# A change to a kernel

A Trainium2 kernel in raw Bass for eight cores. Each change is traced through the code before it is run; then its result is given, and at the end why.

## The inputs

From the reference program:

~~~python
D_MODEL = 2048
BATCH = 1
SEQ = 256
DEPTH = 1
HEAD_DIM = 128
MIX_WIDTH = D_MODEL
DIFF_WIDTH = MIX_WIDTH // 4
DIL_WIDTH = MIX_WIDTH - DIFF_WIDTH
N_DIL_HEADS = DIL_WIDTH // HEAD_DIM
DIL_CONFIGS = ((128, 1), (512, 4), (2048, 16))
DIL_BLOCK = 64
DIFF_QK_DIM = 64
DIFF_V_DIM = 2 * DIFF_QK_DIM
N_DIFF_HEADS = DIFF_WIDTH // DIFF_V_DIM
DIFF_QK_WIDTH = N_DIFF_HEADS * 2 * DIFF_QK_DIM
IN_WIDTH = 3 * DIL_WIDTH + 2 * DIFF_QK_WIDTH + DIFF_WIDTH
Q_BLOCK = 128
ROPE_THETA = 500000.0
ROPE_FRACTION = 4
PEER_HEADS = 8
PEER_N_KEYS = 128
PEER_N_EXPERTS = PEER_N_KEYS * PEER_N_KEYS
PEER_KEY_DIM = 256
PEER_TOPK = 16
PEER_TOKEN_BLOCK = 64
LN_EPS = 1e-5
NEG_BIG = -1e30
DEEPNORM_ALPHA = (2.0 * DEPTH) ** 0.25
DEEPNORM_BETA = (8.0 * DEPTH) ** -0.25
kernel_name = "hybrid_dilated_diffattn_peer_encoder_layer"
_drawn_inputs = setup_inputs
def setup_inputs(seed: int = 0) -> dict:
    key = jax.random.key(seed)
    ks = jax.random.split(key, 20)
    f32 = jnp.float32
    def nrm(k, shape, scale):
        return jax.random.normal(k, shape, f32) * scale
    col_scale = jnp.concatenate([
        jnp.ones((2 * DIL_WIDTH,), f32), jnp.full((DIL_WIDTH,), DEEPNORM_BETA, f32),
        jnp.ones((2 * DIFF_QK_WIDTH,), f32), jnp.full((DIFF_WIDTH,), DEEPNORM_BETA, f32)])
    return {
        "x": nrm(ks[0], (BATCH, SEQ, D_MODEL), 1.0),
        "ln_emb_g": 1.0 + nrm(ks[1], (D_MODEL,), 0.02),
        "ln_emb_b": nrm(ks[2], (D_MODEL,), 0.02),
        "w_in": nrm(ks[3], (DEPTH, D_MODEL, IN_WIDTH), D_MODEL ** -0.5) * col_scale,
        "dil_norm_g": 1.0 + nrm(ks[4], (DEPTH, HEAD_DIM), 0.02),
        "lambda_q1": nrm(ks[5], (DEPTH, DIFF_QK_DIM), 0.1),
        "lambda_k1": nrm(ks[6], (DEPTH, DIFF_QK_DIM), 0.1),
        "lambda_q2": nrm(ks[7], (DEPTH, DIFF_QK_DIM), 0.1),
        "lambda_k2": nrm(ks[8], (DEPTH, DIFF_QK_DIM), 0.1),
        "subln_g": 1.0 + nrm(ks[9], (DEPTH, DIFF_V_DIM), 0.02),
        "w_out": nrm(ks[10], (DEPTH, MIX_WIDTH, D_MODEL), MIX_WIDTH ** -0.5 * DEEPNORM_BETA),
        "ln1_g": 1.0 + nrm(ks[11], (DEPTH, D_MODEL), 0.02),
        "ln1_b": nrm(ks[12], (DEPTH, D_MODEL), 0.02),
        "peer_w_query": nrm(ks[13], (DEPTH, D_MODEL, PEER_HEADS * PEER_KEY_DIM), D_MODEL ** -0.5),
        "peer_sub_keys": nrm(ks[14], (DEPTH, PEER_HEADS, 2, PEER_N_KEYS, PEER_KEY_DIM // 2), (PEER_KEY_DIM // 2) ** -0.5),
        "peer_u": nrm(ks[15], (DEPTH, PEER_N_EXPERTS, D_MODEL), D_MODEL ** -0.5),
        "peer_v": nrm(ks[16], (DEPTH, PEER_N_EXPERTS, D_MODEL), DEEPNORM_BETA),
        "ln2_g": 1.0 + nrm(ks[17], (DEPTH, D_MODEL), 0.02),
        "ln2_b": nrm(ks[18], (DEPTH, D_MODEL), 0.02),
    }
def setup_inputs(seed=0):
    import zlib
    import numpy as np
    out = dict(_drawn_inputs(seed))
    spreads = {}
    factors = {'lambda_q1': 8.0, 'subln_g': 3.18, 'ln2_g': 2.822, 'ln2_b': 2.841}
    for name, (base, spread) in spreads.items():
        noise = np.random.default_rng([zlib.crc32(name.encode()), seed]).standard_normal(out[name].shape)
        drawn = base * np.exp(spread * noise) if base else spread * noise
        out[name] = __import__('jax').numpy.asarray(drawn.astype(out[name].dtype))
    for name, factor in factors.items():
        out[name] = (out[name] * factor).astype(out[name].dtype)
    return out
~~~

## The kernel

This version passes the check below. Parts that the changes do not touch are left out, as marked.

~~~python
import math
import numpy as np
import concourse.bass as bass
from concourse import mybir
from concourse.alu_op_type import AluOpType as ALU
F32 = mybir.dt.float32
U32 = mybir.dt.uint32
I32 = mybir.dt.int32
ACT = mybir.ActivationFunctionType
AX_X = mybir.AxisListType.X
CORES = 8
P = 128
D = 2048
S = 256
OWN = S // CORES
T = S // P
KT = D // P
N = P // OWN
W = D // N
PER = W // P
DH = 128
DIL_HEADS = 12
DIFF_HEADS = 4
HEADS = DIL_HEADS + DIFF_HEADS
GROUPS = HEADS // N
DIFF_DQ = 64
ROPE_THETA = 500000.0
HALF_DIL = DH // 4 // 2
HALF_DIFF = DIFF_DQ // 4 // 2
ROPE_W = 2 * HALF_DIL + 2 * HALF_DIFF
ROT = 2 * HALF_DIL
REST = DH - ROT
MAP_ROT, MAP_REST = ROT // 2, REST // 2
HEADS_ROT = PER * ROT
DIL_CONFIGS = ((128, 1), (512, 4), (2048, 16))
PEER_HEADS = 8
N_KEYS = 128
TOPK = 16
UNITS = PEER_HEADS // N
PICKS = UNITS * TOPK
LN_EPS = 1e-5
ALPHA = 2.0 ** 0.25
LAM_INIT = 0.8 - 0.6 * math.exp(-0.0)
LOWEST = -3.0e38
HALVES = 2
HALF_W = W // HALVES
HALF_D = D // HALVES
assert MAP_ROT == 2 * HALF_DIFF and HEADS_ROT == P and DIFF_HEADS == N and GROUPS == PER
TILES = KT
ROT_TILES = D * HEADS * ROT // (P * D)
QUERY_TILES = TILES // GROUPS
KTS = KT // QUERY_TILES
BLOCK = 32
BLOCKS = REST // BLOCK
KEY_TILES = N * BLOCKS * BLOCK // P
BATCHES = GROUPS + 1
Q0 = ROT_TILES
FRONT = ROT_TILES + QUERY_TILES
GROUP = QUERY_TILES + KEY_TILES
V0 = Q0 + GROUPS * GROUP
O0, E0 = V0 + TILES, V0 + 2 * TILES
Z_AHEAD = 3
SLOTS = 16
C_ROPE = 0
C_ROPEQ = C_ROPE + T * ROPE_W
C_IOTA = C_ROPEQ + ROPE_W
C_CHUNK = C_IOTA + TOPK
C_GAIN = C_CHUNK + N
C_BIAS = C_GAIN + KT
C_END = C_BIAS + KT
def row_group(n, block):
    return block + (block >= n)
def rot_tile(i):
    return 2 * i
def tile_of(n, r):
    return n - (n > r)
def core_order(core):
    return (np.arange(S) + OWN * core) % S
def shape_mask(core):
    pos = core_order(core)
    q, k = pos[:OWN, None], pos[None, :]
    count = np.zeros((OWN, S), np.int64)
    for window, dilation in DIL_CONFIGS:
        near = np.abs(q // dilation - k // dilation) <= window // (2 * dilation)
        count += near & (q % dilation == k % dilation)
    return np.where(count > 0, np.log(np.maximum(count, 1)), -1e30).astype(np.float32)
def shape_constants(core):
# ... lines 88 to 98 left out
    c[:, C_ROPEQ:C_IOTA] = np.tile(rope[:OWN], (N, 1))
# ... lines 100 to 103 left out
    def __init__(self, eng, sem):
        self.eng, self.sem, self.n = eng, sem, 0
    def step(self, ins):
        ins.then_inc(self.sem, 1)
        self.n += 1
        return self.n
    def done(self, ins):
        self.eng.wait_ge(self.sem, self.step(ins))
def encoder_layer(nc, x, constants, log_counts, w_k_rot, w_k, w_q, w_v, w_out, w_query, head_rows, ln_gains,
                  keys_t, peer_u, peer_v, out):
    KB = 1024
    at = [16512]
    def take(name, shape, dt=F32):
        size = 4 * int(np.prod(shape[1:]))
        t = nc.alloc_sbuf_tensor_at(name, shape, dt, offset=at[0])
        at[0] += size + -size % 32
        return t
    def over(name, shape, offset, dt=F32):
        return nc.alloc_sbuf_tensor_at(name, shape, dt, offset=offset)
    cst = take("cst", [P, C_END])
    made = take("made", [P, 3, P])
# ... lines 125 to 147 left out
    HT = at[0]
    hT = take("hT", [P, KT, S])
    QW = at[0]
    qw = take("qw", [P, D])
    qwT_even = take("qwT_even", [P, KT, P])
    STAGE = at[0]
    qwT_odd = take("qwT_odd", [P, KT, P])
    SMALL = at[0]
    kT = take("kT", [P, GROUPS, S])
    probs = take("probs", [P, BATCHES, S])
    OWN_ROWS = at[0]
    h1T = take("h1T", [P, PER, P])
    at[0] += -at[0] % 64
    RING = at[0]
# ... lines 162 to 186 left out
    PICK, KEYS = HT - 16 * KB, HT - 8 * KB
    at[0] = PICK
# ... lines 189 to 193 left out
    pick_pos = take("pick_pos", [P, UNITS, TOPK], U32)
    pick_ij = take("pick_ij", [P, UNITS, 2, TOPK], U32)
    pick_ijf = take("pick_ijf", [P, UNITS, 2, TOPK])
    pick_eq = take("pick_eq", [P, 2, TOPK, TOPK])
    pick_n = take("pick_n", [P, UNITS, 2, TOPK])
    pick_id = take("pick_id", [P, UNITS, TOPK])
    pick_row = take("pick_row", [P, PICKS], U32)
    gate_e = take("gate_e", [P, PICKS])
    gate_s = take("gate_s", [P, 2, UNITS])
    gate = take("gate", [P, PICKS])
    pre = take("pre", [P, PICKS])
    acts = take("acts", [P, PICKS])
    coef = take("coef", [P, PICKS])
    wide_spread = take("wide_spread", [P, N, 6])
    wide_stats = take("wide_stats", [P, 6])
    last_spread = take("last_spread", [P, N, HALVES * 6])
    last_stats = take("last_stats", [P, HALVES, 6])
    half_id = take("half_id", [P, HALVES])
    half_row = take("half_row", [P, HALVES], U32)
    eps = take("eps", [P, 1])
    assert at[0] <= KEYS
    keysT = over("keysT", [P, 2 * PEER_HEADS, N_KEYS], KEYS)
    spread_coef = over("spread_coef", [P, PICKS, OWN], KEYS)
    FREE_SLOTS = (QW + 8 * KB - HT) // (4 * D)
    ROW_SLOTS = FREE_SLOTS + SLOTS
    ALL_TILES = E0 + TILES
    LAST_TILES = ALL_TILES - SLOTS
    rows = [over(f"rows{i}", [P, D], HT + i * 4 * D if i < FREE_SLOTS else
                 RING + (LAST_TILES + i - FREE_SLOTS) % SLOTS * 4 * D) for i in range(ROW_SLOTS)]
    bank = [nc.alloc_psum_tensor(f"bank{b}", [P, W], F32) for b in range(8)]
    ident, same, chunkT = (made[:, i, :] for i in range(3))
    sem = nc.alloc_semaphore
    x_in = [sem(f"x_in{t}") for t in range(T)]
    const_in, mask_in, head_row_in, gain_rows_in, keys_in = (sem(n) for n in (
        "const_in", "mask_in", "head_row_in", "gain_rows_in", "keys_in"))
# ... lines 229 to 246 left out
    z_done, z_act, z_dve = sem("z_done"), sem("z_copied_act"), sem("z_copied_dve")
    o_done = sem("o_done")
    o_squares, o_eps, o_root, o_normed, o_turned, o_copied = (sem("o_" + n) for n in (
        "squares", "eps", "root", "normed", "turned", "copied"))
    gain_spread, gain_out = sem("gain_spread"), sem("gain_out")
    residual = sem("residual")
    wide_st, wide_sum, wide_var, wide_root = (sem("wide_" + n) for n in ("stats", "sums", "var", "root"))
    h1_done, h1_turned, h1_copied = sem("h1_done"), sem("h1_turned"), sem("h1_copied")
    e_out, e_turned, e_copied, ks_done, ks_out = (sem("query_" + n) for n in (
        "out", "turned", "copied", "scored", "scores_out"))
    x_spread, x_out = sem("x_spread"), sem("x_out")
    pick_shift, pick_exp, pick_ready = sem("pick_shift"), sem("pick_exp"), sem("pick_ready")
    row_in = [sem(f"row_in{s}") for s in range(ROW_SLOTS)]
    dotted, gelued, coef_ready, row_used = sem("dotted"), sem("gelued"), sem("coef_ready"), sem("row_used")
    half_ready, half_in = sem("half_ready"), [sem(f"half_in{i}") for i in range(HALVES)]
    eps_filled, last_mean = sem("eps_filled"), sem("last_mean")
    final_done, stored = sem("final_done"), sem("stored")
    def load(eng, tile):
        if tile < FRONT:
            i, j = divmod(tile, 2)
            source = w_k_rot[i] if j == 0 else w_q[i]
        elif tile < V0:
            g, j = divmod(tile - Q0, GROUP)
            source = w_q[g * QUERY_TILES + j] if j < QUERY_TILES else w_k[g * KEY_TILES + j - QUERY_TILES]
        else:
            source = next(array[tile - first] for array, first in (
                (w_query, E0), (w_out, O0), (w_v, V0)) if tile >= first)
        return eng.dma_start(slot(tile)[:], source).then_inc(w_in[tile % SLOTS], 16)
    def slot(tile):
        return ring[tile % SLOTS]
    def wait_tile(eng, tile):
        eng.wait_ge(w_in[tile % SLOTS], 16 * (tile // SLOTS + 1))
    def wait_used(eng, tile):
        i, j = divmod(tile, 2)
        if tile < FRONT and j == 0:
            eng.wait_ge(k_used, (i + 1) * (KT // ROT_TILES))
        elif tile < FRONT:
            eng.wait_ge(w_used, i + 1)
        else:
            eng.wait_ge(w_used, tile - ROT_TILES + 1)
    def rot_weights(kt):
        i, part = divmod(kt, KT // ROT_TILES)
        return ring[rot_tile(i)][:, part * HEADS * ROT:(part + 1) * HEADS * ROT]
    def wait_row(eng, g):
        eng.wait_ge(row_in[g % ROW_SLOTS], 16 * (g // ROW_SLOTS + 1))
    WARM_BANK = 5
    H_BANKS = (6, 7)
    K_BANKS, KT_BANKS = (2, 3), (4, 7)
    CONST_BANKS = K_BANKS
    Q_BANKS = (1, 7)
    QW_BANKS = (0, 1, 2, 3)
    TURN_BANKS = (5, 6)
    SCORE_BANK = 4
    P_BANKS = (0, 1)
    def turn_bank(j):
        return bank[H_BANKS[j % 2]][:]
    def query_tile(g, kt):
        return rot_tile(kt // KTS) + 1 if g == 0 else Q0 + g * GROUP + kt // KTS
    def group_of(b):
        return max(b - 1, 0)
    def key_tile(b, t):
        return Q0 + group_of(b) * GROUP + QUERY_TILES + t
    def wait_weighted(eng, b):
        if b == 0:
            eng.wait_ge(qw_done, 1)
        else:
            wait_used(eng, key_tile(b, KEY_TILES - 1))
    def blocks_of(b):
        return {0: (0, 1), 1: (1, 2)}.get(b, (0, 1, 2))
    def maps_of(g):
        return 2 if g == 0 else 1
    def batches_of(g):
        return slice(0, 2) if g == 0 else slice(g + 1, g + 2)
    def query_bank(g):
        return bank[Q_BANKS[0 if g == 0 else 1]]
    def queries_seen(g):
        return 4 + 3 * g
    def rest_turn_bank(g):
        return bank[TURN_BANKS[0]][:, 0:2 * P] if g == 0 else bank[Q_BANKS[1]][:, P:2 * P]
    def rot_turn_bank(g):
        return bank[TURN_BANKS[1]][:, 0:2 * P] if g == 0 else bank[Q_BANKS[1]][:, 2 * P:3 * P]
    def score_bank(b):
        return bank[Q_BANKS[1] if b == BATCHES - 1 else SCORE_BANK][:, 0:S]
    def qwT(b):
        return qwT_odd if b % 2 else qwT_even
    def wide_turn_bank(b, c):
        return bank[TURN_BANKS[(b * N + c) % 2]][:]
    def qwT_part(b, c):
        return (qwT(b)[:, c * PER:(c + 1) * PER, :],
                wide_turn_bank(b, c).rearrange("p (k q) -> p k q", k=PER))
    def wait_qwT(eng, b, c):
        eng.wait_ge(qwT_dve if c % 2 else qwT_act, b * N // 2 + c // 2 + 1)
    ALL, FIRST, LAST = slice(0, GROUPS * P), slice(0, (GROUPS - 1) * P), slice((GROUPS - 1) * P, GROUPS * P)
    def z_bank(d):
        return bank[(2, 3, 5, 4)[d % 4]]
    O_BANKS = (0, 1, 6, 7)
    X_BANKS = (0, 2, 4, 6)
    QUERY_BANK, QUERY_T_BANK, KEY_S_BANK = (3, 4), (5, 6), (7, 1)
    V_BANKS, FILL_BANK = (2, 4), 6
    FILLED_ROWS, FILLERS = 5, 2
    DIL_SCALE, DIFF_SCALE = DH ** -0.5, DIFF_DQ ** -0.5
    def token_rows(n):
        return slice(n * OWN, (n + 1) * OWN)
    with nc.Block() as block:
        @block.sync
        def _(sp):
            x_v = x.rearrange("(t p) d -> p t d", p=P)
            for t in range(T):
                sp.dma_start(h[:, t, :], x_v[:, t, :]).then_inc(x_in[t], 16)
            for tile in range(ALL_TILES):
                if tile >= SLOTS:
                    wait_used(sp, tile - SLOTS)
                load(sp, tile)
                if tile == O0 - 1 + SLOTS:
                    sp.dma_start(keysT[:], keys_t).then_inc(keys_in, 16)
            sp.wait_ge(final_done, 1)
            sp.dma_start(out[:, 0:HALF_W], final[:, 0:HALF_W]).then_inc(stored, 16)
            sp.wait_ge(stored, HALVES * 16)
        @block.gpsimd
        def _(pool):
            nc.gpsimd.memset(one_row[:], 1.0).then_inc(fills, 1)
            nc.gpsimd.iota(places[:, 0, :], pattern=[[-1, P]], base=P, channel_multiplier=1).then_inc(placed, 1)
            nc.gpsimd.iota(places[:, 1, :], pattern=[[1, N], [0, OWN]], base=P, channel_multiplier=-1).then_inc(placed, 1)
            nc.gpsimd.memset(mhalf[:], -0.5).then_inc(fills, 1)
            pool.wait_ge(fills, 2)
            for t in range(T):
                pool.wait_ge(emb_var, t + 1)
                nc.gpsimd.tensor_tensor(rstd[:, t, 1:2], rstd[:, t, 0:1], mhalf[:, 0:1], ALU.pow).then_inc(emb_root, 1)
# ... lines 375 to 380 left out
            for g in range(2 * PICKS):
# ... lines 382 to 387 left out
                if 0 <= last < PICKS:
                    pool.wait_ge(dotted, last + 1)
                elif last >= PICKS:
                    pool.wait_ge(row_used, last - PICKS + 1)
                if g == 2 * PICKS - 1:
                    pool.wait_ge(half_ready, 1)
                    v_halves = peer_v.rearrange("e (h c) -> (e h) c", h=HALVES)
                    for i in range(HALVES):
                        nc.gpsimd.indirect_dma_start(
                            rows[g % ROW_SLOTS][:, i * HALF_D:(i + 1) * HALF_D], None, v_halves,
# ... lines 398 to 403 left out
        def _(act):
            act.dma_start(cst[:], constants).then_inc(const_in, 16)
            act.dma_start(own_mask[:], log_counts).then_inc(mask_in, 16)
            act.dma_start(head_row[:], head_rows).then_inc(head_row_in, 16)
# ... lines 408 to 418 left out
            def with_gain(to, turned, d, bias):
                return nc.scalar.activation(to, turned, ACT.Identity, bias=bias,
                                            scale=cst[:, C_GAIN + d:C_GAIN + d + 1])
            act.wait_ge(const_in, 16)
            for j in range(KT // 2):
                act.wait_ge(h_turned, j + 1)
                for kt in (2 * j, 2 * j + 1):
                    with_gain(hT[:, kt, :], turn_bank(j)[:, kt % 2 * S:(kt % 2 + 1) * S], kt,
                              cst[:, C_BIAS + kt:C_BIAS + kt + 1]).then_inc(h_copied, 1)
            act.wait_ge(h_copied, KT)
            nc.scalar.activation(own[:], hT[:, :, 0:OWN], ACT.Copy, scale=ALPHA).then_inc(own_ready, 1)
            def queries_out(g):
                wait_used(act, query_tile(g, KT - 1))
                r, queries_of = slice(0, P // 2), query_bank(g)
                if g == 0:
                    for to, first, last in ((q_rest[r, 0, 0:80], 0, 80), (q_rest[r, 1, 80:DH], 80, DH)):
                        nc.scalar.activation(to, queries_of[r, first:last], ACT.Copy, scale=DIFF_SCALE).then_inc(q_out_act, 1)
                else:
                    nc.scalar.activation(q_rest[r, 0, :], queries_of[r, 0:DH], ACT.Copy, scale=DIL_SCALE
                                         ).then_inc(q_out_act, 1)
                for n in (0, 1):
                    nc.scalar.copy(q_turned[token_rows(n), :], queries_of[token_rows(n), n * ROT:(n + 1) * ROT]
                                   ).then_inc(q_out_act, 1)
            def queries_copied(g):
                act.wait_ge(q_rest_turned, g + 1)
                nc.scalar.copy(qT_rest[:, batches_of(g), :], rest_turn_bank(g).rearrange("p (b q) -> p b q", q=P)
                               ).then_inc(q_rest_copied, 1)
            def rotated_queries_copied(g):
                act.wait_ge(q_rot_turned, g + 1)
                nc.scalar.copy(qT_rot[:, batches_of(g), :], rot_turn_bank(g).rearrange("p (b q) -> p b q", q=P)
                               ).then_inc(q_rot_copied, 1)
            def qw_out(b):
                wait_weighted(act, b)
                act.wait_ge(qw_turned, b * N)
                for c in range(0, N, 2):
                    nc.scalar.copy(qw[:, c * W:(c + 1) * W], bank[QW_BANKS[c]][:]).then_inc(qw_act, 1)
            def qwT_out(b):
                for c in range(0, N, 2):
                    act.wait_ge(qw_turned, b * N + c + 1)
                    to, turned = qwT_part(b, c)
                    nc.scalar.copy(to, turned).then_inc(qwT_act, 1)
            def exponentials(b):
                act.wait_ge(maxed, b + 1)
                nc.scalar.activation(probs[:, b, :], probs[:, b, :], ACT.Exp, bias=neg_max[:, b:b + 1], scale=-1.0,
                                     accum_out=den[:, b:b + 1]).then_inc(exped, 1)
# ... lines 464 to 495 left out
            def probs_out(part, columns):
                act.wait_ge(p_turned, part + 1)
                nc.scalar.copy(probsT[:, 0, columns], bank[P_BANKS[0]][:, columns]).then_inc(pT_act, 1)
# ... lines 499 to 503 left out
            for d in range(0, KT, 2):
                act.wait_ge(z_done, d + 1)
                if d == 0:
                    act.wait_ge(diff_bias_done, 1)
                with_gain(zT[:, d, P:], z_bank(d)[:, P:], d, cst[:, C_BIAS + d:C_BIAS + d + 1]).then_inc(z_act, 1)
                with_gain(zT[:, d, 0:P], z_bank(d)[:, 0:P], d, diff_bias[:, d:d + 1]).then_inc(z_act, 1)
            for i, b in enumerate(O_BANKS):
# ... lines 511 to 546 left out
            nc.scalar.activation(root_in[:], gate_s[:, 0, 0:1], ACT.Sqrt)
            act.wait_ge(eps_filled, 1)
            act.wait_ge(last_mean, 1)
            nc.scalar.activation(root[:, 0:1], meanvar[:, 0, 1:2], ACT.Sqrt, bias=eps[:]).then_inc(wide_root, 1)
            act.wait_ge(final_done, HALVES)
            act.dma_start(out[:, HALF_W:W], final[:, HALF_W:W]).then_inc(stored, 16)
        @block.vector
        def _(dve):
# ... lines 555 to 557 left out
            n = step_of(nc.vector.tensor_scalar(places_mod[:], places[:], OWN - 1, None, ALU.bitwise_and))
            nc.vector.tensor_scalar(made[:, 0, :], places[:, 0, :], P, None, ALU.is_equal).then_inc(shaped, 1)
            dve.wait_ge(chain.sem, n)
            nc.vector.tensor_scalar(made[:, 1:3, :], places_mod[:], 0, None, ALU.is_equal).then_inc(shaped, 1)
            for t in range(T):
                dve.wait_ge(x_in[t], 16)
                for q in range(4):
                    n = step_of(nc.vector.bn_stats(emb_stats[:, t, q, :], h[:, t, q * 512:(q + 1) * 512]))
                dve.wait_ge(chain.sem, n)
                done(nc.vector.bn_aggr(meanvar[:, t, :], emb_stats[:, t, :, :]))
                nc.vector.tensor_scalar(rstd[:, t, 0:1], meanvar[:, t, 1:2], LN_EPS, None, ALU.add).then_inc(emb_var, 1)
# ... lines 569 to 577 left out
                def sines():
                    step_of(nc.vector.tensor_tensor(tmp1, x1, sin, ALU.mult))
                    done(nc.vector.tensor_tensor(tmp2, x2, sin, ALU.mult))
                def cosines():
                    step_of(nc.vector.tensor_tensor(x1, x1, cos, ALU.mult))
                    done(nc.vector.tensor_tensor(x2, x2, cos, ALU.mult))
                def sums():
                    step_of(nc.vector.tensor_tensor(x1, x1, tmp2, ALU.subtract))
                    ins = nc.vector.tensor_tensor(x2, x2, tmp1, ALU.add)
                    if last is None:
                        step_of(ins)
                    else:
                        ins.then_inc(last, 1)
                return [sines, cosines, sums]
            def key_rotation(first, heads, width, half, tab, tmp):
                v = k_rows[:, :, first:first + heads * width].rearrange("p t (a w) -> p t a w", w=width)
                tabs = cst[:, C_ROPE:C_ROPEQ].rearrange("p (t w) -> p t w", t=T)
                shape = [P, T, heads, half]
                cos, sin = (tabs[:, :, tab + c * half:tab + (c + 1) * half].unsqueeze(2).broadcast_to(shape)
                            for c in range(2))
                tmps = [tmp[:, c, 0:T * heads * half].rearrange("p (t a w) -> p t a w", t=T, a=heads)
                        for c in range(2)]
                return rotation(v[:, :, :, 0:half], v[:, :, :, half:2 * half], cos, sin, *tmps, k_roped)
# ... lines 601 to 613 left out
            def query_rotation(g):
# ... lines 615 to 623 left out
                for stage in rotation(v[:, :, 0:half], v[:, :, half:width], cos, sin, *tmp):
                    stage()
                dve.wait_ge(chain.sem, chain.n)
                for m in range(maps):
                    part = slice(m * width, (m + 1) * width)
# ... lines 629 to 634 left out
            def qw_out(b):
                wait_weighted(dve, b)
                dve.wait_ge(qw_turned, b * N)
                for c in range(1, N, 2):
                    nc.vector.tensor_copy(qw[:, c * W:(c + 1) * W], bank[QW_BANKS[c]][:]).then_inc(qw_dve, 1)
            def qwT_out(b):
                for c in range(1, N, 2):
                    dve.wait_ge(qw_turned, b * N + c + 1)
                    to, turned = qwT_part(b, c)
                    nc.vector.tensor_copy(to, turned).then_inc(qwT_dve, 1)
            def maxima(b):
                dve.wait_ge(scored, b + 1)
                if group_of(b) > 0:
                    nc.vector.tensor_tensor_reduce(probs[:, b, :], score_bank(b), mask[:], -1.0, -LOWEST,
                                                   ALU.add, ALU.min, neg_max[:, b:b + 1]).then_inc(maxed, 1)
                else:
                    done(nc.vector.tensor_scalar(probs[:, b, :], score_bank(b), -1.0, None, ALU.mult))
                    nc.vector.tensor_reduce(neg_max[:, b:b + 1], probs[:, b, :], AX_X, ALU.min).then_inc(maxed, 1)
            def weigh(b):
                dve.wait_ge(exped, b + 1)
                done(nc.vector.reciprocal(rden[:, b:b + 1], den[:, b:b + 1]))
                if b == 1:
                    done(nc.vector.tensor_tensor(rden[:, b:b + 1], rden[:, b:b + 1], lams[:, 5:6], ALU.mult))
                    dve.wait_ge(weighed, b)
                    nc.vector.scalar_tensor_tensor(probs[:, b, :], probs[:, b, :], rden[:, b:b + 1], probs[:, b - 1, :],
                                                   ALU.mult, ALU.add).then_inc(weighed, 1)
                else:
                    nc.vector.tensor_scalar(probs[:, b, :], probs[:, b, :], rden[:, b:b + 1], None, ALU.mult
                                            ).then_inc(weighed, 1)
            def lambda_sums():
                dve.wait_ge(const_out, 3)
                for m in range(2):
                    done(nc.vector.tensor_tensor(lamv[:, 2 * m, :], lamv[:, 2 * m, :], lamv[:, 2 * m + 1, :], ALU.mult))
                    nc.vector.tensor_reduce(lams[:, m:m + 1], lamv[:, 2 * m, :], AX_X, ALU.add).then_inc(lam_sums, 1)
                step_of(nc.vector.tensor_scalar(gain_h[:, 1, :], gain_h[:, 1, :], 1.0 - LAM_INIT, None, ALU.mult))
            def lambda_difference():
                dve.wait_ge(lam_exps, 1)
                done(nc.vector.tensor_tensor(lams[:, 4:5], lams[:, 3:4], lams[:, 2:3], ALU.subtract))
                done(nc.vector.tensor_scalar(lams[:, 5:6], lams[:, 4:5], LAM_INIT, None, ALU.subtract))
                done(nc.vector.tensor_scalar(lams[:, 6:7], lams[:, 5:6], 1.0, None, ALU.add))
                nc.vector.tensor_scalar(diff_bias[:], cst[:, C_BIAS:C_BIAS + KT], lams[:, 6:7], None, ALU.mult
                                        ).then_inc(diff_bias_done, 1)
# ... lines 677 to 718 left out
            def probs_out(part, columns):
                dve.wait_ge(p_turned, part + 1)
                nc.vector.tensor_copy(probsT[:, 1, columns], bank[P_BANKS[1]][:, columns]).then_inc(pT_dve, 1)
# ... lines 722 to 725 left out
            for d in range(1, KT, 2):
                dve.wait_ge(z_done, d + 1)
                if d == 1:
                    dve.wait_ge(diff_bias_done, 1)
                for c, bias in ((slice(P, GROUPS * P), cst[:, C_BIAS + d:C_BIAS + d + 1]),
                                (slice(0, P), diff_bias[:, d:d + 1])):
                    nc.vector.tensor_scalar(zT[:, d, c], z_bank(d)[:, c], cst[:, C_GAIN + d:C_GAIN + d + 1], bias,
                                            ALU.mult, ALU.add).then_inc(z_dve, 1)
            dve.wait_ge(o_squares, PER)
# ... lines 735 to 739 left out
            def first_norm(source, sums):
                done(nc.vector.bn_stats(wide_stats[:], source[:]))
                nc.vector.tensor_tensor(wide_spread[:], wide_stats[:].unsqueeze(1).broadcast_to([P, N, 6]),
                                        cst[:, C_CHUNK:C_CHUNK + N].unsqueeze(2).broadcast_to([P, N, 6]), ALU.mult
                                        ).then_inc(wide_st, 1)
                dve.wait_ge(wide_sum, 1)
                done(nc.vector.bn_aggr(meanvar[:, 0, :], sums.rearrange("p (n s) -> p n s", n=N)))
                nc.vector.tensor_scalar(rstd[:, 0, 0:1], meanvar[:, 0, 1:2], LN_EPS, None, ALU.add).then_inc(wide_var, 1)
                dve.wait_ge(gain_out, 4)
                done(nc.vector.scalar_tensor_tensor(h1[:], source[:], meanvar[:, 0, 0:1], gains[:, 0, :],
                                                    ALU.subtract, ALU.mult))
                dve.wait_ge(wide_root, 1)
                nc.vector.scalar_tensor_tensor(h1[:], h1[:], rstd[:, 0, 1:2], gains[:, 1, :],
                                               ALU.mult, ALU.add).then_inc(h1_done, 1)
            def last_norm(sums):
                halves = [slice(i * HALF_W, (i + 1) * HALF_W) for i in range(HALVES)]
                for i, b in enumerate(V_BANKS):
                    dve.wait_ge(row_used, PICKS + i)
                    n = step_of(nc.vector.bn_stats(last_stats[:, i, :], bank[b][:, 0:HALF_W]))
                dve.wait_ge(chain.sem, n)
                shape = [P, N, HALVES * 6]
                nc.vector.tensor_tensor(last_spread[:], last_stats[:].rearrange("p h s -> p (h s)").unsqueeze(1)
                                        .broadcast_to(shape),
                                        cst[:, C_CHUNK:C_CHUNK + N].unsqueeze(2).broadcast_to(shape), ALU.mult
                                        ).then_inc(wide_st, 1)
                dve.wait_ge(wide_sum, 2)
                nc.vector.bn_aggr(meanvar[:, 0, :], sums.rearrange("p (n s) -> p n s", n=HALVES * N)).then_inc(last_mean, 1)
                dve.wait_ge(last_mean, 1)
                step_of(nc.vector.tensor_scalar(rstd[:, 0, 0:1], meanvar[:, 0, 1:2], LN_EPS, None, ALU.add))
                for c, b in zip(halves, V_BANKS):
                    step_of(nc.vector.scalar_tensor_tensor(final[:, c], bank[b][:, 0:HALF_W], meanvar[:, 0, 0:1],
                                                           gains[:, 2, c], ALU.subtract, ALU.mult))
                dve.wait_ge(wide_root, 2)
                done(nc.vector.reciprocal(root[:, 1:2], root[:, 0:1]))
                done(nc.vector.scalar_tensor_tensor(root[:, 2:3], root[:, 1:2], rstd[:, 0, 0:1], root[:, 1:2],
                                                    ALU.mult, ALU.mult))
                done(nc.vector.scalar_tensor_tensor(root[:, 3:4], root[:, 2:3], 3.0, root[:, 1:2],
                                                    ALU.subtract, ALU.mult))
                for c in halves:
                    nc.vector.scalar_tensor_tensor(final[:, c], final[:, c], root[:, 3:4], gains[:, 3, c],
                                                   ALU.mult, ALU.add).then_inc(final_done, 1)
            wait_used(dve, O0 + KT - 1)
            first_norm(bank[1], bank[0][:, 0:N * 6])
            for u in range(UNITS):
# ... lines 784 to 786 left out
                for c in range(2):
                    n = step_of(nc.vector.max(tv[:, c, 0:8], sv[:, c, :]))
                dve.wait_ge(chain.sem, n)
                for c in range(2):
                    n = step_of(nc.vector.max_index(ti[:, c, 0:8], tv[:, c, 0:8], sv[:, c, :]))
                dve.wait_ge(chain.sem, n)
                for c in range(2):
                    n = step_of(nc.vector.match_replace(sv[:, c, :], tv[:, c, 0:8], sv[:, c, :], LOWEST))
                dve.wait_ge(chain.sem, n)
                for c in range(2):
                    n = step_of(nc.vector.max(tv[:, c, 8:16], sv[:, c, :]))
                dve.wait_ge(chain.sem, n)
                done(nc.vector.tensor_tensor(cand[:, u], tv[:, 0, :].unsqueeze(2).broadcast_to([P, TOPK, TOPK]),
                                             tv[:, 1, :].unsqueeze(1).broadcast_to([P, TOPK, TOPK]), ALU.add))
                for c in range(2):
                    n = step_of(nc.vector.max_index(ti[:, c, 8:16], tv[:, c, 8:16], sv[:, c, :]))
                flat = cand[:, u].rearrange("p a b -> p (a b)")
                pv, pp = pick_v[:, u], pick_pos[:, u]
                done(nc.vector.max(pv[:, 0:8], flat))
                step_of(nc.vector.tensor_copy(top_if[:, u], ti))
                done(nc.vector.max_index(pp[:, 0:8], pv[:, 0:8], flat))
                done(nc.vector.match_replace(flat, pv[:, 0:8], flat, LOWEST))
# ... lines 809 to 830 left out
            def coefficients(u):
                k = slice(u * TOPK, (u + 1) * TOPK)
                dve.wait_ge(gelued, u + 1)
                done(nc.vector.tensor_tensor(coef[:, k], acts[:, k], gate[:, k], ALU.mult))
                shape = [P, TOPK, OWN]
                nc.vector.tensor_tensor(spread_coef[:, k, :], same[:, 0:OWN].unsqueeze(1).broadcast_to(shape),
                                        coef[:, k].unsqueeze(2).broadcast_to(shape), ALU.mult).then_inc(coef_ready, 1)
            nc.vector.tensor_scalar(final[:], h1[:], ALPHA, None, ALU.mult).then_inc(residual, 1)
            dve.wait_ge(x_out, N)
            for k in range(PICKS):
# ... lines 841 to 846 left out
                if k == TOPK + 2:
                    nc.vector.memset(eps[:], LN_EPS).then_inc(eps_filled, 1)
                    for i in range(HALVES):
                        n = step_of(nc.vector.tensor_scalar(half_id[:, i:i + 1], pick_id[:, UNITS - 1, TOPK - 1:TOPK],
                                                            float(HALVES), float(i), ALU.mult, ALU.add))
                    dve.wait_ge(chain.sem, n)
                    nc.vector.tensor_copy(half_row[:], half_id[:]).then_inc(half_ready, 1)
            coefficients(1)
            last_norm(bank[3][:, 0:N * HALVES * 6])
        @block.tensor
        def _(pe):
            def tiles_of_32(out_bank, stationary, tile, start, stop):
                for n in range(N):
                    ins = nc.tensor.matmul(out_bank[n * OWN:(n + 1) * OWN, :], stationary,
                                           tile[:, n * W:(n + 1) * W], start=start, stop=stop)
                return ins
            def turn_wide(out_bank, src):
                for i in range(PER):
                    ins = nc.tensor.transpose(out_bank[:, i * P:(i + 1) * P], src[:, i * P:(i + 1) * P], ident)
                return ins
            pe.wait_ge(fills, 1)
            pe.wait_ge(shaped, 2)
            pe.wait_ge(mask_in, 16)
            pe.wait_ge(x_in[T - 1], 16)
            nc.tensor.matmul(bank[CONST_BANKS[0]][:, 0:S], same[0:OWN, :], own_mask[:], start=True, stop=True
                             ).then_inc(const_spread, 1)
            pe.wait_ge(head_row_in, 16)
            nc.tensor.matmul(bank[CONST_BANKS[1]][:], one_row[:], head_row[:], start=True, stop=True
                             ).then_inc(const_spread, 1)
            nc.tensor.matmul(bank[WARM_BANK][:, 0:P], same, ident, start=True, stop=True)
            def turn_h(j):
                pe.wait_ge(first_normed, j // 2 + 1)
                pe.wait_ge(second_normed, j + 1)
                if j >= len(H_BANKS):
                    pe.wait_ge(h_copied, 2 * (j - len(H_BANKS) + 1))
                for k in range(2):
                    kt = 2 * j + k
                    for t in range(T):
                        ins = nc.tensor.transpose(turn_bank(j)[:, k * S + t * P:k * S + (t + 1) * P],
                                                  h[:, t, kt * P:(kt + 1) * P], ident)
                ins.then_inc(h_turned, 1)
            def rotated_keys(j):
                if j == 0:
                    pe.wait_ge(const_out, 3)
                for k in range(2):
                    kt = 2 * j + k
                    wait_tile(pe, rot_tile(kt // (KT // ROT_TILES)))
                    for t, b in enumerate(K_BANKS):
                        ins = nc.tensor.matmul(bank[b][:], hT[:, kt, t * P:(t + 1) * P], rot_weights(kt),
                                               start=(kt == 0), stop=(kt == KT - 1))
                    ins.then_inc(k_used, 1)
            def queries(g, first, last):
                for kt in range(first, last):
                    if kt % KTS == 0:
                        wait_tile(pe, query_tile(g, kt))
                    for n in range(N):
                        c = (kt % KTS * N + n) * DH
                        ins = nc.tensor.matmul(query_bank(g)[n * OWN:(n + 1) * OWN, 0:DH], hT[:, kt, 0:OWN],
                                               slot(query_tile(g, kt))[:, c:c + DH], start=(kt == 0), stop=(kt == KT - 1))
                    if kt % KTS == KTS - 1:
                        ins.then_inc(w_used, 1)
# ... lines 908 to 917 left out
            def turn_queries(g):
                pe.wait_ge(q_out_act, queries_seen(g))
                pe.wait_ge(q_out_dve, queries_seen(g))
                for m in range(maps_of(g)):
                    ins = nc.tensor.transpose(rest_turn_bank(g)[:, m * P:(m + 1) * P], q_rest[:, m, :], ident)
                ins.then_inc(q_rest_turned, 1)
            def turn_rotated_queries(g):
                pe.wait_ge(q_roped, g + 2)
                if g == 0:
                    wait_qwT(pe, 0, N - 1)
                for m in range(maps_of(g)):
                    ins = nc.tensor.transpose(rot_turn_bank(g)[:, m * P:(m + 1) * P],
                                              q_rot[:, m].rearrange("p n w -> p (n w)"), ident)
                ins.then_inc(q_rot_turned, 1)
            turn_queries(0)
            def turn_keys():
                pe.wait_ge(k_roped, 2)
                for n in range(N):
                    for t in range(T):
                        c = n % 2 * S + t * P
                        ins = nc.tensor.transpose(bank[KT_BANKS[n // 2]][:, c:c + P],
                                                  k_rows[:, t, n * HEADS_ROT:(n + 1) * HEADS_ROT], ident)
                    if n % 2 == 1:
                        ins.then_inc(k_turned, 1)
# ... lines 942 to 975 left out
            def turn_weights(b, c):
                pe.wait_ge(qw_dve if c % 2 else qw_act, b * N // 2 + c // 2 + 1)
                if b * N + c >= 2:
                    wait_qwT(pe, *divmod(b * N + c - 2, N))
                if b == 1 and c == 1:
                    pe.wait_ge(q_rot_copied, 1)
                turn_wide(wide_turn_bank(b, c), qw[:, c * W:(c + 1) * W]).then_inc(qw_turned, 1)
# ... lines 983 to 1000 left out
            def turn_probs(g):
                pe.wait_ge(weighed, g + 2)
                for k in range(T):
                    ins = nc.tensor.transpose(bank[P_BANKS[k]][:, g * P:(g + 1) * P], probs[:, g + 1, k * P:(k + 1) * P],
                                              ident)
                return ins
            def turn_first_probs(kt):
                if kt == KT // 2:
                    for g in range(GROUPS - 1):
                        ins = turn_probs(g)
                    ins.then_inc(p_turned, 1)
# ... lines 1012 to 1016 left out
            def scores_of(b):
                return lambda step: scores(b, first=step, last=step + 1)
            def beside(b):
                g, turns, products = b + 1, (4, 7, 9, 12), (3, 5, 8, 10)
                def step(kt):
                    if kt == 3:
                        turn_rotated_queries(b)
                    if kt in turns:
                        turn_weights(b + 1, turns.index(kt))
                    if kt in products:
                        i = products.index(kt)
                        if i == 0 and g > 1:
                            pe.wait_ge(q_rot_copied, g)
                        queries(g, i * KTS, (i + 1) * KTS)
                    if kt == KT - 1:
                        turn_queries(g)
                return step
            STEPS = N - 1
# ... lines 1035 to 1043 left out
            def weigh_tokens(d, columns):
                for k in range(T):
                    ins = nc.tensor.matmul(z_bank(d)[:, columns], h[:, k, d * P:(d + 1) * P], probsT[:, k, columns],
                                           start=(k == 0), stop=(k == T - 1))
                return ins
# ... lines 1049 to 1056 left out
            def whole_z(d):
                if d >= 4:
                    pe.wait_ge(z_act if d % 2 == 0 else z_dve, 2 * (d // 2 - 1))
                weigh_tokens(d, LAST if d < Z_AHEAD else ALL).then_inc(z_done, 1)
# ... lines 1061 to 1073 left out
            BEHIND = 1
# ... lines 1075 to 1079 left out
            def spread_gains(which):
                for j in which:
                    rows_j = slice(j * OWN, j * OWN + N)
                    nc.tensor.matmul(bank[2 + j][:], chunkT[rows_j, :], gain_rows[rows_j, :], start=True, stop=True
                                     ).then_inc(gain_spread, 1)
# ... lines 1085 to 1102 left out
            for kt in range(KT):
                i, n = divmod(kt, N)
                wait_tile(pe, O0 + kt)
                tiles_of_32(bank[1], mixT[:, i, n * OWN:(n + 1) * OWN], slot(O0 + kt), False, kt == KT - 1
                            ).then_inc(w_used, 1)
            def sum_stats(which, out_ap, spread):
                pe.wait_ge(wide_st, which + 1)
                nc.tensor.matmul(out_ap, same, spread[:].rearrange("p n s -> p (n s)"), start=True, stop=True
                                 ).then_inc(wide_sum, 1)
            sum_stats(0, bank[0][:, 0:N * 6], wide_spread)
            pe.wait_ge(h1_done, 1)
            pe.wait_ge(gain_out, 4)
            turn_wide(bank[2], h1).then_inc(h1_turned, 1)
            def spread_tokens(parts):
                for n in parts:
                    r = slice(n * OWN, (n + 1) * OWN)
                    nc.tensor.matmul(bank[X_BANKS[n]][:], same[r, :], h1[r, :], start=True, stop=True).then_inc(x_spread, 1)
            pe.wait_ge(h1_copied, 1)
            for u in range(UNITS):
                for kt in range(KT):
                    n_of, i = divmod(kt, PER)
                    tile = E0 + (u * KT + kt) // 2
                    if kt % 2 == 0:
                        wait_tile(pe, tile)
                    if u == 1 and kt == 0:
                        pe.wait_ge(x_out, N)
# ... lines 1129 to 1139 left out
                for c in range(2):
                    ins = nc.tensor.transpose(bank[QUERY_T_BANK[u]][:, c * P:(c + 1) * P], query[:, 2 * u + c, :], ident)
                ins.then_inc(e_turned, 1)
                if u == 0:
# ... lines 1144 to 1146 left out
                for c in range(2):
                    for n in range(N):
                        ins = nc.tensor.matmul(
                            bank[KEY_S_BANK[u]][n * OWN:(n + 1) * OWN, c * N_KEYS:(c + 1) * N_KEYS],
                            queryT[:, 2 * u + c, n * OWN:(n + 1) * OWN], keysT[:, (n * UNITS + u) * 2 + c, :],
                            start=True, stop=True)
                ins.then_inc(ks_done, 1)
            pe.wait_ge(residual, 1)
            for i, b in enumerate(V_BANKS):
                nc.tensor.matmul(bank[b][:, 0:HALF_W], ident, final[:, i * HALF_W:(i + 1) * HALF_W], start=True, stop=False)
            def weigh_half(k, i):
                for n in range(N):
                    c = i * HALF_D + n * HALF_W
                    ins = nc.tensor.matmul(bank[V_BANKS[i]][n * OWN:(n + 1) * OWN, 0:HALF_W], spread_coef[:, k, :],
                                           rows[(PICKS + k) % ROW_SLOTS][:, c:c + HALF_W], start=False, stop=k == PICKS - 1)
                return ins
            for k in range(PICKS - 1):
                wait_row(pe, PICKS + k)
                if k % TOPK == 0:
                    pe.wait_ge(coef_ready, k // TOPK + 1)
                for i in range(HALVES):
                    ins = weigh_half(k, i)
                ins.then_inc(row_used, 1)
                if k >= PICKS - 1 - FILLED_ROWS:
                    for _ in range(FILLERS):
                        nc.tensor.matmul(bank[FILL_BANK][:, 0:HALF_W], ident, x_rep[:, 0:HALF_W], start=True, stop=True)
            for i in range(HALVES):
                pe.wait_ge(half_in[i], 16)
                weigh_half(PICKS - 1, i).then_inc(row_used, 1)
            sum_stats(1, bank[3][:, 0:N * HALVES * 6], last_spread)
def kernel(x, ln_emb_g, ln_emb_b, w_in, dil_norm_g, lambda_q1, lambda_k1, lambda_q2, lambda_k2, subln_g, w_out,
           ln1_g, ln1_b, peer_w_query, peer_sub_keys, peer_u, peer_v, ln2_g, ln2_b):
    import concourse.bacc as _bacc
    from concourse.bass_utils import run_bass_kernel_spmd as _run
    a = np.ascontiguousarray
    dil, diff = DIL_HEADS * DH, DIFF_HEADS * DH
    qa, ka, va, qd, kd, vd = np.split(np.asarray(w_in)[0], np.cumsum([dil, dil, dil, diff, diff]), axis=1)
    def tiles(m):
        return a(np.asarray(m).reshape(TILES, P, D))
    def by_rotation(dil_part, diff_part):
        dil_part = dil_part.reshape(D, DIL_HEADS, DH)
        diff_part = diff_part.reshape(D, DIFF_HEADS, 2, DIFF_DQ)
        rot = np.concatenate([diff_part[..., :MAP_ROT].reshape(D, DIFF_HEADS, ROT), dil_part[:, :, :ROT]], axis=1)
        rest = np.concatenate([diff_part[..., MAP_ROT:].reshape(D, DIFF_HEADS, REST), dil_part[:, :, ROT:]], axis=1)
        return rot.reshape(D, GROUPS, N, ROT), rest.reshape(D, GROUPS, N, BLOCKS, BLOCK)
    q_rot, q_rest = by_rotation(qa, qd)
    k_rot, k_rest = by_rotation(ka, kd)
    q_all = np.empty((D, GROUPS, N, N, BLOCK), np.float32)
    w_k = np.empty((GROUPS, KEY_TILES, N, BLOCK, D), np.float32)
    for n in range(N):
        q_all[:, :, n, n] = q_rot[:, :, n]
        for block in range(BLOCKS):
            r = row_group(n, block)
            q_all[:, :, n, r] = q_rest[:, :, n, block]
            w_k[:, tile_of(n, r), r] = k_rest[:, :, n, block].transpose(1, 2, 0)
    shared = {
        "w_k_rot": a(k_rot.reshape(ROT_TILES, KT // ROT_TILES, P, HEADS * ROT).transpose(0, 2, 1, 3)
                     .reshape(ROT_TILES, P, D)),
        "w_k": a(w_k.reshape(GROUPS * KEY_TILES, P, D)),
        "w_q": a(q_all.reshape(QUERY_TILES, KTS, P, GROUPS, N, DH).transpose(3, 0, 2, 1, 4, 5).reshape(TILES, P, D)),
        "w_v": tiles(np.concatenate([vd, va], axis=1)),
        "w_out": tiles(np.concatenate([np.asarray(w_out)[0][dil:], np.asarray(w_out)[0][:dil]], axis=0)),
        "w_query": tiles(np.asarray(peer_w_query)[0].reshape(KT // 2, 2, P, N, UNITS, 2 * P)
                         .transpose(4, 0, 2, 1, 3, 5)),
        "head_rows": a(np.concatenate([dil_norm_g, subln_g, lambda_q1, lambda_k1, lambda_q2, lambda_k2], axis=1)),
        "ln_gains": a(np.stack([np.asarray(v)[0].reshape(N, W) for v in (ln1_g, ln1_b, ln2_g, ln2_b)], axis=1)),
        "keys_t": a(np.asarray(peer_sub_keys)[0].transpose(3, 0, 1, 2).reshape(P, 2 * PEER_HEADS, N_KEYS)),
        "peer_u": a(np.asarray(peer_u)[0]),
        "peer_v": a(np.asarray(peer_v)[0].reshape(-1, N, HALVES, HALF_W).transpose(0, 2, 1, 3).reshape(-1, D)),
    }
    tokens = np.asarray(x)[0]
    emb = [np.asarray(v).reshape(KT, P).T for v in (ln_emb_g, ln_emb_b)]
    in_maps = [{"x": a(tokens[core_order(c)]), "constants": a(np.concatenate([shape_constants(c), *emb], axis=1)), "log_counts": shape_mask(c),
                **shared} for c in range(CORES)]
    nc = _bacc.Bacc("TRN2", target_bir_lowering=False, num_devices=1)
    order = ["x", "constants", "log_counts", "w_k_rot", "w_k", "w_q", "w_v", "w_out", "w_query", "head_rows", "ln_gains",
             "keys_t", "peer_u", "peer_v"]
    args = [nc.dram_tensor(n, in_maps[0][n].shape, F32, kind="ExternalInput").ap() for n in order]
    args.append(nc.dram_tensor("wide_out", (P, W), F32, kind="ExternalOutput").ap())
    encoder_layer(nc, *args)
    r = _run(nc, in_maps, core_ids=list(range(CORES)))
    wide = [r.results[c]["wide_out"].reshape(N, OWN, W).transpose(1, 0, 2).reshape(OWN, D) for c in range(CORES)]
    return np.concatenate(wide, axis=0)[None]
~~~

## The check

Each version is built for the chip and then run in the instruction-level simulator with its race detector on. The run must end, and the outputs must be finite and agree with the reference within bounds. A version can fail by a data race, a semaphore race, a deadlock, NaN or inf, wrong values, a read of memory that it has not written, or a refusal by the build. The simulator fills memory that was never written with NaN and refuses most reads of bytes that still belong to an earlier tile. The race detector takes semaphore waits and drains, with what follows from them, as order. Queue order serves between TensorE's matmuls and transposes, except in the row-tile case below; on another engine it does not order a compute instruction's write after an earlier compute instruction's read, whatever the distance. It also counts as data races, when nothing orders them, two engines on one PSUM bank and 32-partition quadrant, reads included; two matmuls from different row tiles of one tiling mode into one bank and quadrant; and two Pool instructions in which different Q7 cores both read or both write the same 16 partitions, the cores being counted from each operand's start partition. A wait on an engine's compute instruction covers its earlier compute instructions. Most reads of SBUF or PSUM bytes last written under another tensor's name are refused, padding included.

## Change 1, to the kernel above

~~~diff
--- before.py
+++ after.py
@@ -206,7 +206,6 @@
     coef = take("coef", [P, PICKS])
     wide_spread = take("wide_spread", [P, N, 6])
     wide_stats = take("wide_stats", [P, 6])
-    last_spread = take("last_spread", [P, N, HALVES * 6])
     last_stats = take("last_stats", [P, HALVES, 6])
     half_id = take("half_id", [P, HALVES])
     half_row = take("half_row", [P, HALVES], U32)
@@ -259,7 +258,7 @@
     row_in = [sem(f"row_in{s}") for s in range(ROW_SLOTS)]
     dotted, gelued, coef_ready, row_used = sem("dotted"), sem("gelued"), sem("coef_ready"), sem("row_used")
     half_ready, half_in = sem("half_ready"), [sem(f"half_in{i}") for i in range(HALVES)]
-    eps_filled, last_mean = sem("eps_filled"), sem("last_mean")
+    eps_filled, last_st, last_sum, last_mean = (sem(n) for n in ("eps_filled", "last_stats", "last_sums", "last_mean"))
     final_done, stored = sem("final_done"), sem("stored")
     def load(eng, tile):
         if tile < FRONT:
@@ -755,14 +754,8 @@
                 halves = [slice(i * HALF_W, (i + 1) * HALF_W) for i in range(HALVES)]
                 for i, b in enumerate(V_BANKS):
                     dve.wait_ge(row_used, PICKS + i)
-                    n = step_of(nc.vector.bn_stats(last_stats[:, i, :], bank[b][:, 0:HALF_W]))
-                dve.wait_ge(chain.sem, n)
-                shape = [P, N, HALVES * 6]
-                nc.vector.tensor_tensor(last_spread[:], last_stats[:].rearrange("p h s -> p (h s)").unsqueeze(1)
-                                        .broadcast_to(shape),
-                                        cst[:, C_CHUNK:C_CHUNK + N].unsqueeze(2).broadcast_to(shape), ALU.mult
-                                        ).then_inc(wide_st, 1)
-                dve.wait_ge(wide_sum, 2)
+                    nc.vector.bn_stats(last_stats[:, i, :], bank[b][:, 0:HALF_W]).then_inc(last_st, 1)
+                dve.wait_ge(last_sum, HALVES)
                 nc.vector.bn_aggr(meanvar[:, 0, :], sums.rearrange("p (n s) -> p n s", n=HALVES * N)).then_inc(last_mean, 1)
                 dve.wait_ge(last_mean, 1)
                 step_of(nc.vector.tensor_scalar(rstd[:, 0, 0:1], meanvar[:, 0, 1:2], LN_EPS, None, ALU.add))
@@ -873,7 +866,7 @@
             pe.wait_ge(head_row_in, 16)
             nc.tensor.matmul(bank[CONST_BANKS[1]][:], one_row[:], head_row[:], start=True, stop=True
                              ).then_inc(const_spread, 1)
-            nc.tensor.matmul(bank[WARM_BANK][:, 0:P], same, ident, start=True, stop=True)
+            nc.tensor.matmul(bank[WARM_BANK][:, 0:3 * P], same, made[:].rearrange("p i q -> p (i q)"), start=True, stop=True)
             def turn_h(j):
                 pe.wait_ge(first_normed, j // 2 + 1)
                 pe.wait_ge(second_normed, j + 1)
@@ -1170,10 +1163,17 @@
                 if k >= PICKS - 1 - FILLED_ROWS:
                     for _ in range(FILLERS):
                         nc.tensor.matmul(bank[FILL_BANK][:, 0:HALF_W], ident, x_rep[:, 0:HALF_W], start=True, stop=True)
+            def sum_half(i):
+                pe.wait_ge(last_st, i + 1)
+                for n in range(N):
+                    c = (i * N + n) * 6
+                    ins = nc.tensor.matmul(bank[3][:, c:c + 6], same[token_rows(n), :], last_stats[token_rows(n), i, :],
+                                           start=True, stop=True)
+                ins.then_inc(last_sum, 1)
             for i in range(HALVES):
                 pe.wait_ge(half_in[i], 16)
                 weigh_half(PICKS - 1, i).then_inc(row_used, 1)
-            sum_stats(1, bank[3][:, 0:N * HALVES * 6], last_spread)
+                sum_half(i)
 def kernel(x, ln_emb_g, ln_emb_b, w_in, dil_norm_g, lambda_q1, lambda_k1, lambda_q2, lambda_k2, subln_g, w_out,
            ln1_g, ln1_b, peer_w_query, peer_sub_keys, peer_u, peer_v, ln2_g, ln2_b):
     import concourse.bacc as _bacc
~~~

### Trace

**Step 1. The hunks in order.**
- Hunk 1 removes the SBUF tensor `last_spread` [P, N, HALVES * 6]. The names taken after it (`last_stats`, `half_id`, `half_row`, `eps`) move down.
- Hunk 2 adds the semaphores `last_st` and `last_sum`; `eps_filled` and `last_mean` remain.
- Hunk 3, in `last_norm`, removes the chain wait and the spreading `tensor_tensor`. Each `bn_stats` now increments `last_st`, and the wait on `wide_sum` 2 becomes a wait on `last_sum` HALVES.
- Hunk 4 widens the warm matmul from 128 columns of `ident` to 384 columns of `made`, into bank 5.
- Hunk 5 adds `sum_half(i)`: four matmuls into bank 3 from `same[token_rows(n), :]` and `last_stats[token_rows(n), i, :]`. It replaces `sum_stats(1, ...)`.

**Step 2. Space and names.** `last_spread` was 4 * 8 * 6... corrected: N * HALVES * 6 = 4 * 2 * 6 = 48 fp32, or 192 bytes. The later tensors move down by 192, a multiple of 32, so alignment is kept and `assert at[0] <= KEYS` gets looser. Does any use of `last_spread` remain? The `tensor_tensor` and the `sum_stats(1, ...)` call are both deleted. The semaphore string "last_stats" equals a tensor's name, but "wide_stats" already names both a semaphore (`sem("wide_" + n)`) and a `take`, so the two kinds share strings in a kernel that builds. ROW_SLOTS is (16 + 8) / 8 + 16 = 19, so two more semaphores stay far below 256, the number on the core, of which some are reserved.

**Step 3. The warm matmul.** The moving operand is `made[:]`, 3 * 128 = 384 fp32 columns, and bank 5 holds 512. Who wrote it? `made[:, 0, :]` increments `shaped`, and `made[:, 1:3, :]` increments it again. The tensor queue has `pe.wait_ge(shaped, 2)` ahead of the matmul, so all three planes exist. Stationary `same` is plane 1, under the same wait. It spans all 128 rows, so it is no narrow row tile. No other engine is given bank 5 in the start-up lines printed around it, and later TensorE writes into it follow in queue order. This hunk closes.

**Step 4. Does the new handshake end?** The loop over k = 0..30 increments `row_used` 31 times. At i = 0, `weigh_half(31, 0)` makes it 32 = PICKS. The vector queue waits `row_used` 32, runs `bn_stats` on bank 2 and increments `last_st` to 1. `sum_half(0)` waits for 1, then its last matmul makes `last_sum` 1. At i = 1 the tensor queue waits `half_in[1]`, makes `row_used` 33, vector reads bank 4 and makes `last_st` 2, and `sum_half(1)` makes `last_sum` 2. `dve.wait_ge(last_sum, HALVES)` then passes. Each `half_in` comes from a DMA gated by `half_ready`, which vector issued before `coefficients(1)`. There is no cycle.

**Step 5. The removed waits.** The chain wait protected `last_stats` on its way to the spread op. Now `pe.wait_ge(last_st, i + 1)` protects it on its way to the PE. Does the other use of `wide_sum` still work? `first_norm` waits for 1 and `sum_stats(0, ...)` supplies it. `wide_root` 2 still comes from the scalar queue's second `Sqrt`, gated by `last_mean`. The aggregate waits for both sums, which follow both `bn_stats`. Those counts agree.

**Step 6. Values.** `places[:, 0, :]` is 128 + p - f, and masking it with 31 gives zero where p and f agree modulo 32, which is `same`. With rows 32n to 32n+31 only, output partition f gets `last_stats[32n + f % 32, i, :]`. Column c = (i * 4 + n) * 6: i=0, n=0 gives 0; i=0, n=3 gives 18; i=1, n=0 gives 24; i=1, n=3 gives 42. The last write covers 42..47, so all 48 columns are filled. `bn_aggr` sees eight groups of six, ordered half first instead of chunk first. Each group covers 256 values, so the order changes the mean and variance only by rounding. Each `start=True` clears bits and not earlier data, so it does not destroy finished columns. Arithmetically the hunk is sound.

**Step 7. Engines in bank 3.** While `sum_half(0)` writes bank 3, vector can be at most waiting for `row_used` 33 or reading bank 4. The weighted products write banks 2 and 4. The `bn_aggr` that reads bank 3 waits for `last_sum` 2. No cross-engine meeting appears in bank 3 among these lines.

**Step 8. Do the four matmuls of `sum_half` order against each other?** The operands are `same[token_rows(n), :]` and `last_stats[token_rows(n), i, :]`, where `token_rows(n)` is `slice(n * OWN, (n + 1) * OWN)`:
- n=0: SBUF partitions 0..31, row tile 0
- n=1: partitions 32..63, row tile 32
- n=2: partitions 64..95, row tile 64
- n=3: partitions 96..127, row tile 96

The stationary has 128 columns, so every one writes `bank[3][:, c:c + 6]` on all 128 partitions, hence all four quadrants of bank 3. All share one tiling mode, 32 rows by 128 columns. Between n=0 and n=1 there is no wait at all; the only increment follows n=3.

Can queue order stand in? The Trainium skill's PSUM page states that two TensorE writes from different row tiles of one mode into one bank and quadrant collide, with an error from four fp32 columns per matmul upwards, and it leaves the synchronisation to software. These matmuls write six columns. Disjoint columns do not help, because the rule is by bank and quadrant. The check likewise takes queue order between TensorE's matmuls and transposes, except across row tiles of one mode in one bank and quadrant.

The neighbouring helpers differ here: `spread_tokens` sends row group n to `bank[X_BANKS[n]]`, and `spread_gains` sends group j to `bank[2 + j]`, one bank for each row tile. `tiles_of_32` and `weigh_half` use full 128-row operands with 32-partition outputs, which are column tiles. The removed `sum_stats(1, ...)` used all rows of `same` in one matmul. So the suspicion stands: n=0 and n=1 at i=0 are an unordered pair in bank 3.

**Step 9. Between halves.** `sum_half(1)` starts after `last_st` 2, whose `bn_stats` waited for `row_used` 33. That increment is on a TensorE matmul issued after all of `sum_half(0)`, and a wait on an engine's compute instruction covers its earlier compute instructions. The pair across halves is therefore ordered; the fault lies within each half.

**Step 10. Weighing.** Space, names, counts, values and the warm matmul all close. The row-tile conflict in bank 3 is present on every schedule, first at i=0 between n=0 and n=1, before the aggregate is read. No earlier fault was found. The forecast is a data race in the form of a PSUM bank conflict between TensorE row tiles.

Verdict before the run: it fails with a data race (chance of passing: 4 in 100).

### Result

The version failed with a data race.

~~~text
PsumBankConflict: PSUM bank conflict (core 0): PE WRITE(bank3) and the earlier PE WRITE(bank3) both use PSUM bank 3, partitions 0-31, and nothing orders them: the earlier instruction is PE instruction #1526 and engine PE is only synchronized with PE instructions through #1525. PSUM collision: two Tensor Engine matmuls from different row tiles (stationary operands at SBUF partitions 0 and 32, tiling mode 32x128) write the same PSUM bank quadrant (partitions 0-127 and 0-127) without ordering. The PE array runs different row tiles of one tiling mode concurrently; on trn2 this is NRT error 1004 (PSUM_COLLISION) at 4 or more fp32 columns per matmul and silently wrong sums at 1-2 columns.
Prior Instruction I-3140 :  PE Matmult wait:S[last_stats]>=1 out=[dt.float32@bank3_set:[[512, 128], [1, 6]]] in=[dt.float32@last_stats_139_set:[[12, 32], [1, 6]], dt.float32@made_50_set+128:[[384, 32], [1, 128]]] start_tensor_calc=True stop_tensor_calc=True tile_size=(32, 128) tile_position=(0, 0) 
Current Instruction I-3141 :  PE Matmult out=[dt.float32@bank3_set+6:[[512, 128], [1, 6]]] in=[dt.float32@last_stats_139_set+384:[[12, 32], [1, 6]], dt.float32@made_50_set+12416:[[384, 32], [1, 128]]] start_tensor_calc=True stop_tensor_calc=True tile_size=(32, 128) tile_position=(32, 0) 
~~~

## Why change 1 failed

Another version passed the same check. Against the failing version (the hunks that bear on the fault; 2 others are left out):

~~~diff
--- before.py
+++ after.py
@@ -206,6 +206,7 @@
     coef = take("coef", [P, PICKS])
     wide_spread = take("wide_spread", [P, N, 6])
     wide_stats = take("wide_stats", [P, 6])
+    last_spread = take("last_spread", [P, N, HALVES * 6])
     last_stats = take("last_stats", [P, HALVES, 6])
     half_id = take("half_id", [P, HALVES])
     half_row = take("half_row", [P, HALVES], U32)
@@ -258,7 +259,7 @@
     row_in = [sem(f"row_in{s}") for s in range(ROW_SLOTS)]
     dotted, gelued, coef_ready, row_used = sem("dotted"), sem("gelued"), sem("coef_ready"), sem("row_used")
     half_ready, half_in = sem("half_ready"), [sem(f"half_in{i}") for i in range(HALVES)]
-    eps_filled, last_st, last_sum, last_mean = (sem(n) for n in ("eps_filled", "last_stats", "last_sums", "last_mean"))
+    eps_filled, last_mean = sem("eps_filled"), sem("last_mean")
     final_done, stored = sem("final_done"), sem("stored")
     def load(eng, tile):
         if tile < FRONT:
@@ -754,8 +759,14 @@
                 halves = [slice(i * HALF_W, (i + 1) * HALF_W) for i in range(HALVES)]
                 for i, b in enumerate(V_BANKS):
                     dve.wait_ge(row_used, PICKS + i)
-                    nc.vector.bn_stats(last_stats[:, i, :], bank[b][:, 0:HALF_W]).then_inc(last_st, 1)
-                dve.wait_ge(last_sum, HALVES)
+                    n = step_of(nc.vector.bn_stats(last_stats[:, i, :], bank[b][:, 0:HALF_W]))
+                dve.wait_ge(chain.sem, n)
+                shape = [P, N, HALVES * 6]
+                nc.vector.tensor_tensor(last_spread[:], last_stats[:].rearrange("p h s -> p (h s)").unsqueeze(1)
+                                        .broadcast_to(shape),
+                                        cst[:, C_CHUNK:C_CHUNK + N].unsqueeze(2).broadcast_to(shape), ALU.mult
+                                        ).then_inc(wide_st, 1)
+                dve.wait_ge(wide_sum, 2)
                 nc.vector.bn_aggr(meanvar[:, 0, :], sums.rearrange("p (n s) -> p n s", n=HALVES * N)).then_inc(last_mean, 1)
                 dve.wait_ge(last_mean, 1)
                 step_of(nc.vector.tensor_scalar(rstd[:, 0, 0:1], meanvar[:, 0, 1:2], LN_EPS, None, ALU.add))
@@ -1163,17 +1174,10 @@
                 if k >= PICKS - 1 - FILLED_ROWS:
                     for _ in range(FILLERS):
                         nc.tensor.matmul(bank[FILL_BANK][:, 0:HALF_W], ident, x_rep[:, 0:HALF_W], start=True, stop=True)
-            def sum_half(i):
-                pe.wait_ge(last_st, i + 1)
-                for n in range(N):
-                    c = (i * N + n) * 6
-                    ins = nc.tensor.matmul(bank[3][:, c:c + 6], same[token_rows(n), :], last_stats[token_rows(n), i, :],
-                                           start=True, stop=True)
-                ins.then_inc(last_sum, 1)
             for i in range(HALVES):
                 pe.wait_ge(half_in[i], 16)
                 weigh_half(PICKS - 1, i).then_inc(row_used, 1)
-                sum_half(i)
+            sum_stats(1, bank[3][:, 0:N * HALVES * 6], last_spread)
 def kernel(x, ln_emb_g, ln_emb_b, w_in, dil_norm_g, lambda_q1, lambda_k1, lambda_q2, lambda_k2, subln_g, w_out,
            ln1_g, ln1_b, peer_w_query, peer_sub_keys, peer_u, peer_v, ln2_g, ln2_b):
     import concourse.bacc as _bacc
~~~

The fault is inside `sum_half`. For each `n` it issues a matmul whose operands are `same[token_rows(n), :]` and `last_stats[token_rows(n), i, :]`, 32 SBUF partitions starting at 0, 32, 64 and 96. That puts the four matmuls in four row tiles of one mode, 32x128.

All four write `bank[3][:, c:c + 6]` on 128 partitions, with no wait between them. At i=0, I-3140 writes columns 0 to 5 from partition 0, and I-3141 writes columns 6 to 11 from partition 32 (`last_stats` offset 384 = 32 * 12). Their columns are disjoint, but the bank and its four quadrants are the same. Both the message and the PSUM page say that different row tiles need ordering there.

The passing version drops `sum_half`. It multiplies the statistics by the chunk columns into `last_spread`, and a single 128-row `sum_stats(1, ...)` writes bank 3. With no 32-row matmuls left in this sum, the pair is gone, so this cures the fault instead of silencing the check.

A chip would be harmed too: the page gives error 1004 at 4 or more fp32 columns per matmul, and each of these writes 6 (not run).

The trace in hindsight. Step 8 decided it: it named bank 3, i=0 and the pair n=0, n=1, exactly the message's pair, with six columns and mode 32x128. Step 7 is only loose where it allows a read of bank 4 during `sum_half(0)`: by step 9 that read waits for `row_used` 33, which comes after all of `sum_half(0)`. The recounts hold: `row_used` reaches 32 and 33, the columns run 0 to 47, and ROW_SLOTS is 19.

Step 2's "stay far below 256" rests partly on semaphore declarations that are left out, and step 4's source for `half_in` on left-out DMA lines. The result settles the row-tile doubt. It does not settle the values in step 6 or the later handshake, since the run stopped at the first pair of `sum_half(0)`.

To carry over. When one full-height matmul is replaced by several on 32-partition slices of the contraction rows, check that matmuls from different row tiles do not write the same PSUM bank and quadrant unordered; disjoint columns and TensorE queue order do not protect them.
